# A change to a kernel

A Trainium2 kernel in Tile. Each change is traced through the code before it is run; then its result is given, and at the end why.

## The inputs

From the reference program:

~~~python
D_MODEL = 1024
BATCH = 1
SEQ = 256
DEPTH = 1
GRID_W = 64
DA_HEADS = 4
DA_HEAD_DIM = 64
DA_V_DIM = 2 * DA_HEAD_DIM
DA_WIDTH = DA_HEADS * DA_V_DIM
Q_BLOCK = 128
ROPE_THETA = 10000.0
NA_HEADS = 8
NA_HEAD_DIM = 64
NA_WIDTH = NA_HEADS * NA_HEAD_DIM
NA_KH_MAX = 8
NA_KW = 16
N_BRANCHES = 2
IN_COLS = 3 * DA_WIDTH + 3 * NA_WIDTH + N_BRANCHES * D_MODEL
IN_SPLITS = (DA_WIDTH, 2 * DA_WIDTH, 3 * DA_WIDTH,
             3 * DA_WIDTH + NA_WIDTH, 3 * DA_WIDTH + 2 * NA_WIDTH,
             3 * DA_WIDTH + 3 * NA_WIDTH)
N_EXPERTS = 32
TOP_K = 4
D_EXPERT = 1024
SWIGLU_ALPHA = 1.702
SWIGLU_LIMIT = 7.0
MOE_BLOCK = 256
LN_EPS = 1e-5
RMS_EPS = 1e-5
DEEPNORM_ALPHA = (2 * DEPTH) ** 0.25
DEEPNORM_BETA = (8 * DEPTH) ** -0.25
kernel_name = "hybrid_diffattn_natten_moe_deepnorm"
_drawn_inputs = setup_inputs
def setup_inputs(seed: int = 0) -> dict:
    key = jax.random.key(seed)
    ks = jax.random.split(key, 24)
    L = DEPTH
    f32 = jnp.float32
    def nrm(k, shape, s):
        return jax.random.normal(k, shape, f32) * s
    col_scale = jnp.concatenate([
        jnp.ones((2 * DA_WIDTH,), f32), jnp.full((DA_WIDTH,), DEEPNORM_BETA, f32),
        jnp.ones((2 * NA_WIDTH,), f32), jnp.full((NA_WIDTH,), DEEPNORM_BETA, f32),
        jnp.ones((N_BRANCHES * D_MODEL,), f32)])
    return {
        "x": nrm(ks[0], (BATCH, SEQ, D_MODEL), 1.0),
        "w_in": nrm(ks[1], (L, D_MODEL, IN_COLS), D_MODEL ** -0.5) * col_scale,
        "b_in": nrm(ks[2], (L, IN_COLS), 0.02),
        "lambda_q1": nrm(ks[3], (L, DA_HEAD_DIM), 0.1),
        "lambda_k1": nrm(ks[4], (L, DA_HEAD_DIM), 0.1),
        "lambda_q2": nrm(ks[5], (L, DA_HEAD_DIM), 0.1),
        "lambda_k2": nrm(ks[6], (L, DA_HEAD_DIM), 0.1),
        "subln_g": 1.0 + nrm(ks[7], (L, DA_V_DIM), 0.02),
        "rpb": nrm(ks[8], (L, NA_HEADS, 2 * NA_KH_MAX - 1, 2 * NA_KW - 1), 0.02),
        "w_branch_da": nrm(ks[9], (L, DA_WIDTH, D_MODEL), DA_WIDTH ** -0.5),
        "w_branch_na": nrm(ks[10], (L, NA_WIDTH, D_MODEL), NA_WIDTH ** -0.5),
        "w_out": nrm(ks[11], (L, D_MODEL, D_MODEL), D_MODEL ** -0.5) * DEEPNORM_BETA,
        "ln1_g": 1.0 + nrm(ks[12], (L, D_MODEL), 0.02),
        "ln1_b": nrm(ks[13], (L, D_MODEL), 0.02),
        "w_router": nrm(ks[14], (L, D_MODEL, N_EXPERTS), D_MODEL ** -0.5),
        "b_router": nrm(ks[15], (L, N_EXPERTS), 0.01),
        "w_mlp1": nrm(ks[16], (L, N_EXPERTS, D_MODEL, 2 * D_EXPERT), D_MODEL ** -0.5),
        "b_mlp1": nrm(ks[17], (L, N_EXPERTS, 2 * D_EXPERT), 0.02),
        "w_mlp2": nrm(ks[18], (L, N_EXPERTS, D_EXPERT, D_MODEL), D_EXPERT ** -0.5) * DEEPNORM_BETA,
        "b_mlp2": nrm(ks[19], (L, N_EXPERTS, D_MODEL), 0.02),
        "ln2_g": 1.0 + nrm(ks[20], (L, D_MODEL), 0.02),
        "ln2_b": nrm(ks[21], (L, D_MODEL), 0.02),
    }
def setup_inputs(seed=0):
    import zlib
    import numpy as np
    out = dict(_drawn_inputs(seed))
    spreads = {}
    factors = {'lambda_q1': 4.462,
     'lambda_k1': 3.372,
     'lambda_q2': 47.733,
     'subln_g': 4.156,
     'rpb': 48.772,
     'b_router': 3.014,
     'b_mlp1': 8.0,
     'b_mlp2': 6.504,
     'ln2_g': 8.718,
     'ln2_b': 8.107}
    for name, (base, spread) in spreads.items():
        noise = np.random.default_rng([zlib.crc32(name.encode()), seed]).standard_normal(out[name].shape)
        drawn = base * np.exp(spread * noise) if base else spread * noise
        out[name] = __import__('jax').numpy.asarray(drawn.astype(out[name].dtype))
    for name, factor in factors.items():
        out[name] = (out[name] * factor).astype(out[name].dtype)
    return out
~~~

## The kernel

This version passes the check below.

~~~python
import math
from contextlib import ExitStack
import concourse.bass as bass
import concourse.tile as tile
from concourse import mybir
from concourse._compat import with_exitstack
from concourse.masks import make_identity
F32 = mybir.dt.float32
F32R = mybir.dt.float32r
I32 = mybir.dt.int32
AF = mybir.ActivationFunctionType
ALU = mybir.AluOpType
AX = mybir.AxisListType
T = 256
D = 1024
NE = 32
CAP = 64
RING = 11
SPL = 4
AHEAD = (4, 7)
ALPHA = 2.0 ** 0.25
LN_EPS = 1e-5
LAM_INIT = 0.8 - 0.6 * math.exp(-0.3 * 0)
LIMIT = 7.0
SIG = 1.702
NEG = -1.0e30
@with_exitstack
def block_kernel(ctx: ExitStack, tc: tile.TileContext, x, xT, w_in, cols_in, b_v, lam_v,
                 rpbx, w_da, w_na, w_out, ln1_g, ln1_b, w_router, b_router,
                 w1, b1, w2, b2, ln2_g, ln2_b, consts, out):
    nc = tc.nc
    keep = ctx.enter_context(tc.tile_pool(name="keep", bufs=1))
    ringp = ctx.enter_context(tc.tile_pool(name="ring", bufs=RING))
    splp = ctx.enter_context(tc.tile_pool(name="spl", bufs=SPL))
    big = ctx.enter_context(tc.tile_pool(name="big", bufs=1))
    pp = ctx.enter_context(tc.tile_pool(name="pp", bufs=1, space=bass.MemoryType.PSUM))
    def act(o, i, f=AF.Copy, **kw):
        return nc.scalar.activation(o, i, f, **kw)
    def tt(o, a, b, op):
        return nc.vector.tensor_tensor(out=o, in0=a, in1=b, op=op)
    def bc(src, parts=128):
        n = src.shape[-1]
        return bass.AP(tensor=src.tensor, offset=src.offset, ap=[[0, parts], [1, n]])
    chunks = []
    for g in range(10):
        for s in range(2):
            chunks.append((w_in[s * 512:(s + 1) * 512, g * 512:(g + 1) * 512]
                           .rearrange("(k p) c -> p k c", p=128), 4))
    for half in range(2):
        for w in (w_da, w_na):
            chunks.append((w[:, half * 512:(half + 1) * 512].rearrange("(k p) c -> p k c", p=128), 4))
    for s in range(4):
        chunks.append((w_out[s * 256:(s + 1) * 256, :].rearrange("(k p) c -> p k c", p=128), 2))
    N1 = len(chunks)
    def m1c(e, c):
        return w1[e, c * 128:(c + 1) * 128, :].rearrange("(k p) c -> p k c", p=128), 1
    def m2c(e, c):
        return w2[e, c * 256:(c + 1) * 256, :].rearrange("(p k) c -> p k c", p=128), 2
    seq = []
    for e in range(NE + 1):
        if e < NE:
            seq += [("m1", e, c) for c in range(8)]
        if e:
            seq += [("m2", e - 1, c) for c in range(4)]
    for kind, e, c in seq:
        chunks.append((m1c if kind == "m1" else m2c)(e, c))
    NCH = len(chunks)
    ring = {}
    EXTRA = tuple(N1 + j for j in AHEAD)
    queue = [i for i in range(NCH) if i not in EXTRA]
    home = {}
    def spl_tile():
        return splp.tile([128, 2048], F32, name="ring2", tag="sp")
    def an_tile():
        return big.tile([128, 2048], F32, name="ring3", tag="an")
    def ring_tile():
        return ringp.tile([128, 2048], F32, name="ring")
    def feed(where=ring_tile, i=None, eng=nc.sync):
        if i is None:
            if not queue:
                return
            i = queue.pop(0)
        src, k = chunks[i]
        t = where()
        v = t.rearrange("p (k c) -> p k c", k=k)
        if i == 0:
            for j in range(4):
                eng.dma_start(v[:, j], src[:, j])
                load_x(j)
        elif i < 3:
            for j in range(2):
                eng.dma_start(v[:, 2 * j:2 * j + 2], src[:, 2 * j:2 * j + 2])
        else:
            eng.dma_start(v, src)
        ring[i] = t
        home[i] = where
    def refill(i):
        if i not in EXTRA:
            feed(home[i])
    parts = {}
    def split_tile():
        t = splp.tile([128, 2, 1024], F32R, name="sp", tag="sp")
        return t[:, 0], t[:, 1]
    def split(i):
        if i < N1 and (i, 0) not in parts:
            for u in range(2):
                s = ring[i][:, u * 1024:(u + 1) * 1024]
                ws = split_tile()
                act(ws[0], s)
                tt(ws[1], s, ws[0].bitcast(F32), ALU.subtract)
                k = chunks[i][1] // 2
                parts[i, u] = [w.rearrange("p (k c) -> p k c", k=k) for w in ws]
    def wsplit(i):
        k = chunks[i][1] // 2
        p = [parts.pop((i, u)) for u in range(2)]
        return [lambda r, cols=slice(None), n=n: p[r // k][n][:, r % k, cols] for n in range(2)]
    ident = keep.tile([128, 128], F32, name="ident")
    lstrict = keep.tile([128, 128], F32, name="lstrict")
    ones = keep.tile([128, 128], F32, name="ones")
    eps = keep.tile([128, 1], F32, name="eps")
    warm = keep.tile([128, 1], F32, name="warm")
    maskM = keep.tile([128, 2, NE], F32, name="maskM")
    gates = keep.tile([128, 2, NE], F32, name="gates")
    posm = keep.tile([128, 2, NE], F32, name="posm")
    most = keep.tile([1, 1], I32, name="most")
    wr = keep.tile([128, 8, NE], F32, name="wr")
    br = keep.tile([NE, 2], F32, name="br")
    make_identity(nc, ident)
    nc.vector.memset(ones, 1.0)
    nc.vector.memset(eps, LN_EPS)
    act(warm, eps, AF.Exp)
    nc.gpsimd.affine_select(out=lstrict, in_=ones, compare_op=ALU.is_gt, fill=0.0, base=0,
                            pattern=[[1, 128]], channel_multiplier=-1)
    def preload(f, after):
        act(warm[0:1], after, f, scale=0.0, bias=eps[0:1])
    after = {}
    def at(key, f, *a):
        after.setdefault(key, []).append((f, a))
    def run_after(key):
        for f, a in after.pop(key, ()):
            f(*a)
    p1_scope = ctx.enter_context(ExitStack())
    p1 = p1_scope.enter_context(tc.tile_pool(name="p1", bufs=1))
    xTt = big.tile([128, 8, T], F32, name="xTt", tag="an")
    col = keep.tile([128, 57], F32, name="col")
    binT, gcol, g1col, b1col = col[:, 0:40], col[:, 40:41], col[:, 41:49], col[:, 49:57]
    cst = p1.tile([128, 2 * T + 64], F32, name="cst")
    cs = cst[:, 0:2 * T].rearrange("p (a t) -> p a t", a=2)
    msk = cst[:, 2 * T:]
    lamt = p1.tile([128, 4, 64], F32, name="lamt")
    def load_x(q):
        nc.sync.dma_start(xTt[:, 2 * q:2 * q + 2],
                          xT[256 * q:256 * q + 256, :].rearrange("(k p) t -> p k t", p=128))
    p = pp.tile([128, 512], F32, name="tp", bufs=1)
    for j in range(10):
        nc.tensor.matmul(p[:, 0:128], lhsT=ones, rhs=ones, start=True, stop=True)
    bv = [p1.tile([128, 1, 512], F32, name="bv", tag="nb", bufs=3) for j in range(2)]
    for i in range(RING):
        feed()
        if i == 2:
            nc.sync.dma_start(col, cols_in)
            nc.sync.dma_start(cst, consts)
        if i == 4:
            nc.sync.dma_start(lamt.rearrange("p a b -> p (a b)"), bc(lam_v))
            for j in range(2):
                nc.sync.dma_start(bv[j][:, 0], bc(b_v[j]))
    XH = big.tile([128, 8, T], F32R, name="XH", tag="xh")
    XL = big.tile([128, 8, T], F32R, name="XL", tag="xl")
    w0 = [[w.rearrange("p (k c) -> p k c", k=2) for w in split_tile()] for u in range(2)]
    for j in range(4):
        u, r = divmod(j, 2)
        v = ring[0][:, j * 512:(j + 1) * 512]
        parts[0, u] = w0[u]
        act(w0[u][0][:, r], v)
        tt(w0[u][1][:, r], v, w0[u][0][:, r].bitcast(F32), ALU.subtract)
        s = slice(2 * j, 2 * j + 2)
        act(XH[:, s], xTt[:, s])
        tt(XL[:, s], xTt[:, s], XH[:, s].bitcast(F32), ALU.subtract)
    nlam = p1.tile([128, 1], F32, name="nlam")
    lt = p1.tile([128, 2, 64], F32, name="lt")
    ls = p1.tile([128, 2], F32, name="ls")
    def neg_lam():
        tt(lt[:, 0], lamt[:, 0], lamt[:, 1], ALU.mult)
        tt(lt[:, 1], lamt[:, 2], lamt[:, 3], ALU.mult)
        nc.vector.tensor_reduce(out=ls, in_=lt, axis=AX.X, op=ALU.add)
        act(ls, ls, AF.Exp)
        tt(nlam, ls[:, 1:2], ls[:, 0:1], ALU.subtract)
        nc.vector.tensor_scalar(nlam, nlam, -LAM_INIT, None, op0=ALU.add)
        nc.vector.tensor_scalar(gcol, gcol, 1.0 - LAM_INIT, None, op0=ALU.mult)
    qk_da = big.tile([128, 8, T], F32, name="qk_da", tag="qkd")
    qk_na = big.tile([128, 8, T], F32, name="qk_na", tag="qkn")
    vt = [big.tile([128, 2, 512], F32, name=f"v{j}") for j in range(2)]
    pj = {}
    def proj_t(i):
        g, s = divmod(i, 2)
        wh, wl = wsplit(i)
        if s == 0:
            pj[g] = pp.tile([128, 4, T], F32, name="pj", bufs=2)
        for k in range(4):
            kk = s * 4 + k
            for c in range(4):
                cc = slice(c * 128, (c + 1) * 128)
                for j, (a, b) in enumerate(((wh, XH), (wl, XH), (wh, XL))):
                    nc.tensor.matmul(pj[g][:, c], lhsT=a(k, cc), rhs=b[:, kk],
                                     start=(kk == 0 and j == 0 and c % 2 == 0),
                                     stop=(kk == 7 and j == 2), skip_group_check=True)
    def proj_v(i):
        g, s = divmod(i, 2)
        wh, wl = wsplit(i)
        if s == 0:
            pj[g] = pp.tile([128, 2, 512], F32, name="pj", bufs=2)
        for k in range(4):
            kk = s * 4 + k
            for h in range(2):
                hh = slice(h * 128, (h + 1) * 128)
                for j, (a, b) in enumerate(((XH, wh), (XH, wl), (XL, wh))):
                    nc.tensor.matmul(pj[g][:, h], lhsT=a[:, kk, hh], rhs=b(k),
                                     start=(kk == 0 and j == 0), stop=(kk == 7 and j == 2),
                                     skip_group_check=True)
    def evac_t(g, dst, f=AF.Identity):
        for c in range(4):
            act(dst[:, c], pj[g][:, c], f, bias=binT[:, 4 * g + c:4 * g + c + 1])
    def rope(dst, g):
        cb = cs[:, 0:1].to_broadcast([128, 2, T])
        for u in range(2):
            qb = p1.tile([128, 2, T], F32, name="qb", tag="pr", bufs=2)
            for c in range(2):
                act(qb[:, c], pj[g][:, 2 * u + c], AF.Identity,
                    bias=binT[:, 4 * g + 2 * u + c:4 * g + 2 * u + c + 1])
            tm = p1.tile([128, 2, T], F32, name="tm", tag="w", bufs=2)
            for r in range(4):
                a, b = 32 * r, 32 * (r ^ 1)
                tt(tm[b:b + 32], qb[a:a + 32], cs[a:a + 32, 1:2].to_broadcast([32, 2, T]), ALU.mult)
            d = dst[:, 2 * u:2 * u + 2]
            tt(d, qb, cb, ALU.mult)
            tt(d, d, tm, ALU.add)
    def evac_v(g, j):
        tt(vt[j], pj[g], bv[j].to_broadcast([128, 2, 512]), ALU.add)
    SC, W, WT = {}, {}, {}
    aTsq = big.tile([128, 2, 4, T], F32, name="aTsq", tag="nh")
    aT, sq = aTsq[:, 0], aTsq[:, 1]
    PV = {}
    def da_scores(h):
        for c in range(2):
            SC[h, c] = pp.tile([128, 2, T], F32, name="sc", bufs=2)
        for q in range(2):
            for c in range(2):
                cc = slice(c * 64, (c + 1) * 64)
                nc.tensor.matmul(SC[h, c][:, q], lhsT=qk_da[cc, h, q * 128:(q + 1) * 128],
                                 rhs=qk_da[cc, 4 + h, :], start=True, stop=True)
    def da_softmax(h):
        pr = {}
        sms = {}
        for c in range(2):
            sc = SC.pop((h, c))
            sm = sms[c] = p1.tile([128, 4, 2], F32, name="sm", bufs=4)
            nc.vector.tensor_reduce(out=sm[:, 0], in_=sc, axis=AX.X, op=ALU.max)
            nc.vector.tensor_scalar(sm[:, 1], sm[:, 0], -0.125, None, op0=ALU.mult)
            pr[c] = p1.tile([128, 2, T], F32, name="pr", bufs=2)
            for q in range(2):
                act(pr[c][:, q], sc[:, q], AF.Exp, bias=sm[:, 1, q:q + 1], scale=0.125,
                    accum_out=sm[:, 2, q:q + 1])
            nc.vector.reciprocal(out=sm[:, 3], in_=sm[:, 2])
        W[h] = p1.tile([128, 2, T], F32, name="w", bufs=2)
        for q in range(2):
            nc.vector.tensor_scalar(pr[1][:, q], pr[1][:, q], sms[1][:, 3, q:q + 1], nlam,
                                    op0=ALU.mult, op1=ALU.mult)
            nc.vector.scalar_tensor_tensor(out=W[h][:, q], in0=pr[0][:, q], scalar=sms[0][:, 3, q:q + 1],
                                           in1=pr[1][:, q], op0=ALU.mult, op1=ALU.add)
    def w_transpose(key):
        w = W.pop(key)
        tp = pp.tile([128, 2, T], F32, name="tp", bufs=1)
        for q in range(2):
            for k in range(2):
                nc.tensor.transpose(tp[:, k, q * 128:(q + 1) * 128], w[:, q, k * 128:(k + 1) * 128], ident)
        WT[key] = p1.tile([128, 2, T], F32, name="wt", bufs=2)
        act(WT[key], tp)
    def da_pv(h):
        wt = WT.pop(h)
        pv = pp.tile([128, T], F32, name="pv", bufs=1)
        for k in range(2):
            nc.tensor.matmul(pv, lhsT=vt[0][:, k, h * 128:(h + 1) * 128], rhs=wt[:, k],
                             start=(k == 0), stop=(k == 1))
        act(aT[:, h], pv)
        act(sq[:, h], aT[:, h], AF.Square)
    AA = big.tile([128, 2, 4, T], F32R, name="AA", tag="an")
    AH, AL = AA[:, 0], AA[:, 1]
    def da_norm(u):
        hh = slice(2 * u, 2 * u + 2)
        ms = pp.tile([128, 2, T], F32, name="tp", bufs=1)
        nc.tensor.matmul(ms, lhsT=ones, rhs=sq[:, hh], start=True, stop=True)
        rs = p1.tile([128, 2, T], F32, name="tm", tag="w", bufs=2)
        act(rs, ms, AF.Sqrt, scale=1.0 / 128.0, bias=eps)
        nc.vector.reciprocal(out=rs, in_=rs)
        nc.vector.scalar_tensor_tensor(out=rs, in0=aT[:, hh], scalar=gcol, in1=rs,
                                       op0=ALU.mult, op1=ALU.mult)
        act(AH[:, hh], rs)
        tt(AL[:, hh], rs, AH[:, hh].bitcast(F32), ALU.subtract)
    NB = {}
    def na_bias(h):
        NB[h] = p1.tile([128, 2, T], F32, name="nb", bufs=3)
        nc.sync.dma_start(NB[h], rpbx[h].rearrange("(q p) k -> p q k", p=128))
        v = NB[h].rearrange("p q (r c) -> p (q r) c", c=64)
        nc.gpsimd.tensor_tensor(out=v, in0=v, in1=msk[:, None, :].to_broadcast([128, 8, 64]), op=ALU.add)
    def na_scores(h):
        rr = slice((h % 2) * 64, (h % 2) * 64 + 64)
        SC["n", h] = pp.tile([128, 2, T], F32, name="sc", bufs=2)
        for q in range(2):
            nc.tensor.matmul(SC["n", h][:, q], lhsT=qk_na[rr, h // 2, q * 128:(q + 1) * 128],
                             rhs=qk_na[rr, 4 + h // 2, :], start=True, stop=True)
    def na_softmax(h):
        sc = SC.pop(("n", h))
        nb = NB.pop(h)
        s = p1.tile([128, 2, T], F32, name="pr", bufs=2)
        nc.vector.scalar_tensor_tensor(out=s, in0=sc, scalar=0.125, in1=nb, op0=ALU.mult, op1=ALU.add)
        sm = p1.tile([128, 4, 2], F32, name="sm", bufs=4)
        nc.vector.tensor_reduce(out=sm[:, 0], in_=s, axis=AX.X, op=ALU.max)
        nc.vector.tensor_scalar(sm[:, 1], sm[:, 0], -1.0, None, op0=ALU.mult)
        w = p1.tile([128, 2, T], F32, name="w", bufs=2)
        W["n", h] = w
        for q in range(2):
            act(w[:, q], s[:, q], AF.Exp, bias=sm[:, 1, q:q + 1], accum_out=sm[:, 2, q:q + 1])
        nc.vector.reciprocal(out=sm[:, 3], in_=sm[:, 2])
        for q in range(2):
            nc.vector.tensor_scalar(w[:, q], w[:, q], sm[:, 3, q:q + 1], None, op0=ALU.mult)
    NN = []
    def na_alloc():
        n = big.tile([128, 2, 4, T], F32R, name="NN", tag="nh")
        NN.extend((n[:, 0], n[:, 1]))
    def na_pv(h):
        wt = WT.pop(("n", h))
        r = (h % 2) * 64
        if h % 2 == 0:
            PV["n"] = pp.tile([128, T], F32, name="pv", bufs=1)
        pv = PV["n"]
        for k in range(2):
            nc.tensor.matmul(pv[r:r + 64], lhsT=vt[1][:, k, h * 64:(h + 1) * 64], rhs=wt[:, k],
                             start=(k == 0), stop=(k == 1), skip_group_check=True)
        if h % 2 == 1:
            act(NN[0][:, h // 2], pv)
            tt(NN[1][:, h // 2], pv, NN[0][:, h // 2].bitcast(F32), ALU.subtract)
    G = {}
    YB = {}
    MT = {}
    def gate_alloc(n):
        G[n] = big.tile([128, 8, T], F32, name="gate" + n, tag={"a": "qkd", "b": "qkn"}[n])
    def gate(n, g, half, f):
        evac_t(g, G[n][:, 4 * half:4 * half + 4], f)
    def branch(i):
        half, n = divmod(i - 20, 2)
        wh, wl = wsplit(i)
        h_, l_ = ((AH, AL), NN)[n]
        y = pp.tile([128, 4, T], F32, name="pj", bufs=2)
        YB[half, n] = y
        for c in range(4):
            cc = slice(c * 128, (c + 1) * 128)
            for k in range(4):
                for j, (a, b) in enumerate(((wh, h_), (wl, h_), (wh, l_))):
                    nc.tensor.matmul(y[:, c], lhsT=a(k, cc), rhs=b[:, k],
                                     start=(k == 0 and j == 0 and c % 2 == 0),
                                     stop=(k == 3 and j == 2), skip_group_check=True)
    def gate_a(half):
        y = YB[half, 0]
        for u in range(2):
            g = slice(4 * half + 2 * u, 4 * half + 2 * u + 2)
            tt(G["a"][:, g], G["a"][:, g], y[:, 2 * u:2 * u + 2], ALU.mult)
    def merge(half):
        y = YB[half, 1]
        if half == 0:
            MT["h"] = big.tile([128, 8, T], F32R, name="MH", tag="xh")
            MT["l"] = big.tile([128, 8, T], F32R, name="ML", tag="xl")
        gb = G["b"]
        for u in range(2):
            g = slice(4 * half + 2 * u, 4 * half + 2 * u + 2)
            tt(gb[:, g], gb[:, g], y[:, 2 * u:2 * u + 2], ALU.mult)
            tt(gb[:, g], gb[:, g], G["a"][:, g], ALU.add)
            act(MT["h"][:, g], gb[:, g])
            tt(MT["l"][:, g], gb[:, g], MT["h"][:, g].bitcast(F32), ALU.subtract)
    OUT = {}
    def outproj(steps):
        ws = {s: wsplit(24 + s) for s in steps}
        if 0 in steps:
            for t in range(2):
                for h in range(2):
                    nm = ("sc", "sc", "tp", "pv")[2 * t + h]
                    OUT[t, h] = pp.tile([128, 512], F32, name=nm, bufs=2 if nm == "sc" else 1)
        for t in range(2):
            tk = slice(t * 128, (t + 1) * 128)
            for h in range(2):
                hs = slice(h * 512, (h + 1) * 512)
                for s in steps:
                    wh, wl = ws[s]
                    for k in range(2):
                        kk = 2 * s + k
                        for j, (a, b) in enumerate(((MT["h"], wh), (MT["h"], wl), (MT["l"], wh))):
                            nc.tensor.matmul(OUT[t, h], lhsT=a[:, kk, tk], rhs=b(k, hs),
                                             start=(kk == 0 and j == 0), stop=(kk == 7 and j == 2),
                                             skip_group_check=True)
    late = {}
    def late_loads():
        late["x"] = big.tile([128, 2, D], F32, name="xres", tag="an")
        nc.sync.dma_start(late["x"], x.rearrange("(q p) d -> p q d", p=128))
        for nm, src in (("g", ln1_g), ("b", ln1_b)):
            late[nm] = big.tile([128, D], F32, name="ln" + nm, tag="v" + str(int(nm == "b")))
            nc.sync.dma_start(late[nm], bc(src))
    def router_loads():
        nc.sync.dma_start(wr, w_router.rearrange("(k p) e -> p k e", p=128))
        nc.sync.dma_start(br[:, 0:1], b_router.rearrange("(e o) -> e o", o=1))
    def router_fold():
        p = pp.tile([128, 512], F32, name="tp", bufs=1)
        for k in range(8):
            nc.tensor.matmul(p[:NE, 0:1], lhsT=wr[:, k], rhs=b1col[:, k:k + 1], start=(k == 0), stop=(k == 7))
        tt(br[:, 1:2], br[:, 0:1], p[:NE, 0:1], ALU.add)
        tt(wr, wr, g1col.rearrange("p (k o) -> p k o", o=1).to_broadcast([128, 8, NE]), ALU.mult)
    at(2, rope, qk_da[:, 0:4], 0)
    at(5, neg_lam)
    at(4, rope, qk_da[:, 4:8], 1)
    at(6, evac_v, 2, 0)
    for h in range(4):
        at(6 + h, da_scores, h)
        at(6 + h, da_softmax, h)
        at(7 + h, w_transpose, h)
        at(8 + h, da_pv, h)
    at(8, evac_t, 3, qk_na[:, 0:4])
    at(10, evac_t, 4, qk_na[:, 4:8])
    at(12, evac_v, 5, 1)
    at(12, da_norm, 0)
    at(12, da_norm, 1)
    at(12, na_alloc)
    for h, i in enumerate((11, 12, 13, 14, 14, 15, 16, 16)):
        at(i - 2, na_bias, h)
        at(i, na_scores, h)
        at(i, na_softmax, h)
        at(i + 1, w_transpose, ("n", h))
        at(i + 2, na_pv, h)
    at(13, gate_alloc, "a")
    at(14, gate, "a", 6, 0, AF.Identity)
    at(16, gate, "a", 7, 1, AF.Identity)
    at(17, gate_alloc, "b")
    at(18, lambda: act(G["a"], G["a"], AF.Sigmoid))
    at(18, gate, "b", 8, 0, AF.Sigmoid)
    at(20, gate, "b", 9, 1, AF.Sigmoid)
    at(21, gate_a, 0)
    at(21, merge, 0)
    at(23, gate_a, 1)
    at(23, merge, 1)
    at(20, router_loads)
    at(22, router_fold)
    at(23, late_loads)
    at(23, lambda: preload(AF.Sqrt, G["b"][0:1, 7, 0:1]))
    for i in range(N1):
        if i + 1 < N1:
            split(i + 1)
        if i < 20:
            (proj_v if i // 2 in (2, 5) else proj_t)(i)
        elif i < 24:
            branch(i)
        elif i < 26:
            outproj((i - 24,))
        elif i == 27:
            outproj((2, 3))
        refill(i)
        if i == N1 - 1:
            for j in range(SPL):
                feed(spl_tile)
        run_after(i)
        if i == 18:
            p1_scope.close()
            p2 = ctx.enter_context(tc.tile_pool(name="p2", bufs=1))
            extra_scope = ctx.enter_context(ExitStack())
            extra = extra_scope.enter_context(tc.tile_pool(name="extra", bufs=len(EXTRA)))
            for j in EXTRA:
                feed(lambda: extra.tile([128, 2048], F32, name="extra"), j, nc.gpsimd)
    slot = p2.tile([128, CAP], F32, name="slot")
    slotp = p2.tile([128, 1], F32, name="slotp")
    stack = p2.tile([128, NE], F32R, name="stack")
    for j in range(2):
        nc.gpsimd.iota(slotp[j * CAP:(j + 1) * CAP], pattern=[[0, 1]], base=1, channel_multiplier=1,
                       allow_small_or_imprecise_dtypes=True)
    for j in range(3):
        nc.vector.tensor_copy(stack[j * NE:(j + 1) * NE], ident[:NE, :NE])
    alid = p2.tile([128, 128], F32, name="alid")
    nc.gpsimd.iota(slot, pattern=[[1, CAP]], base=1, channel_multiplier=0,
                   allow_small_or_imprecise_dtypes=True)
    nc.gpsimd.tensor_scalar(alid, ident, ALPHA, None, op0=ALU.mult)
    order = ctx.enter_context(ExitStack())
    order.enter_context(tc.manual_schedule())
    xs1 = [big.tile([128, 2, D], F32R, name=f"x1{j}", tag=("qkd", "qkn")[j]) for j in range(2)]
    x1 = big.tile([128, 2, D], F32, name="x1", tag="nh")
    xn = late["x"]
    st = [keep.tile([128, 2, 6], F32, name="bnst", bufs=2) for t in range(2)]
    mv = [keep.tile([128, 4], F32, name="bnmv", bufs=2) for t in range(2)]
    def cut(h):
        return slice(h * 512, (h + 1) * 512)
    def residual(t, h):
        v = x1[:, t, cut(h)]
        nc.vector.scalar_tensor_tensor(out=v, in0=xn[:, t, cut(h)], scalar=ALPHA, in1=OUT[t, h],
                                       op0=ALU.mult, op1=ALU.add)
        nc.vector.bn_stats(out=st[t][:, h, :], in_=v)
    def normal(t):
        m = mv[t]
        nc.vector.bn_aggr(out=m[:, 0:2], in_=st[t])
        act(m[:, 2:3], m[:, 1:2], AF.Sqrt, bias=eps)
        nc.vector.reciprocal(out=m[:, 3:4], in_=m[:, 2:3])
        for h in range(2):
            nc.vector.tensor_scalar(xn[:, t, cut(h)], x1[:, t, cut(h)], m[:, 0:1], m[:, 3:4],
                                    op0=ALU.subtract, op1=ALU.mult)
    def affine(t, h, eng=nc.vector):
        v = x1[:, t, cut(h)]
        eng.tensor_tensor(out=v, in0=xn[:, t, cut(h)], in1=late["g"][:, cut(h)], op=ALU.mult)
        eng.tensor_tensor(out=v, in0=v, in1=late["b"][:, cut(h)], op=ALU.add)
    x1T = big.tile([128, 8, T], F32, name="x1T", tag="xh")
    lgs = {}
    def x1_high(t, h):
        act(xs1[0][:, t, cut(h)], x1[:, t, cut(h)])
    def x1_low(t, h):
        tt(xs1[1][:, t, cut(h)], x1[:, t, cut(h)], xs1[0][:, t, cut(h)].bitcast(F32), ALU.subtract)
    def turn(t):
        pt = [pp.tile([128, 4, 128], F32, name="sc", bufs=2) for u in range(2)]
        for u in range(2):
            for k in range(4):
                nc.tensor.transpose(pt[u][:, k], xn[:, t, (4 * u + k) * 128:(4 * u + k + 1) * 128], ident)
            act(x1T[:, 4 * u:4 * u + 4, t * 128:(t + 1) * 128], pt[u])
    def logits(t):
        pl = pp.tile([128, 512], F32, name="tp", bufs=1)
        for k in range(8):
            nc.tensor.matmul(pl[:NE, 0:128], lhsT=wr[:, k], rhs=x1T[:, k, t * 128:(t + 1) * 128],
                             start=(k == 0), stop=(k == 7))
        lt_ = keep.tile([NE, 128], F32, name="lgT", bufs=1)
        act(lt_, pl[:NE, 0:128], AF.Identity, bias=br[:, 1:2])
        lgs[t] = lt_
    def logits_rows(t):
        p = pp.tile([128, 512], F32, name="pv", bufs=1)
        nc.tensor.transpose(p[:, 0:NE], lgs[t], ident[:NE, :NE])
        lgs[t] = p
    def choose(t):
        pl = lgs[t][:, 0:NE]
        m8 = keep.tile([128, 8], F32, name="m8", bufs=2)
        nc.vector.max(out=m8, in_=pl)
        nm = keep.tile([128, 2], F32, name="nm", bufs=2)
        lr = keep.tile([128, NE], F32, name="lr", bufs=2)
        top = keep.tile([128, 8], F32, name="top", bufs=2)
        nc.vector.memset(top[:, 4:8], -3.0e38)
        nc.vector.tensor_copy(top[:, 0:4], m8[:, 0:4])
        nc.vector.match_replace(out=lr, in_to_replace=top, in_values=pl, imm_value=-3.4e38)
        tt(maskM[:, t], lr, pl, ALU.not_equal)
        lg = keep.tile([128, NE], F32, name="lg", bufs=2)
        nc.vector.tensor_copy(lg, pl)
        nc.vector.tensor_scalar(nm[:, 0:1], m8[:, 0:1], -1.0, None, op0=ALU.mult)
        lgs[t] = lg, nm
    PC = {}
    def count(t):
        PC[t] = pp.tile([128, 512], F32, name="sc", bufs=2)
        if t == 1:
            nc.tensor.matmul(PC[t][:, 0:NE], lhsT=ones, rhs=maskM[:, 0], start=True, stop=False)
        nc.tensor.matmul(PC[t][:, 0:NE], lhsT=lstrict, rhs=maskM[:, t], start=(t == 0), stop=True)
    def place(t):
        nc.vector.scalar_tensor_tensor(out=posm[:, t], in0=PC[t][:, 0:NE], scalar=1.0, in1=maskM[:, t],
                                       op0=ALU.add, op1=ALU.mult)
    def softmax_gates():
        for t in range(2):
            lg, nm = lgs[t]
            ex = keep.tile([128, NE], F32, name="ex", bufs=2)
            act(ex, lg, AF.Exp, bias=nm[:, 0:1])
            nc.vector.scalar_tensor_tensor(out=ex, in0=ex, scalar=1.0, in1=maskM[:, t], op0=ALU.mult,
                                           op1=ALU.mult, accum_out=nm[:, 1:2])
            nc.vector.reciprocal(out=nm[:, 1:2], in_=nm[:, 1:2])
            nc.vector.tensor_scalar(gates[:, t], ex, nm[:, 1:2], None, op0=ALU.mult)
            if t == 1:
                preload(AF.Sigmoid, ex[0:1, 0:1])
        pn = pp.tile([128, 512], F32, name="pv", bufs=1)
        for t in range(2):
            nc.tensor.matmul(pn[0:1, 0:NE], lhsT=ones[:, 0:1], rhs=maskM[:, t], start=(t == 0), stop=(t == 1))
        cmax = keep.tile([1, 1], F32, name="cmax")
        nc.vector.tensor_reduce(out=cmax, in_=pn[0:1, 0:NE], axis=AX.X, op=ALU.max)
        nc.vector.tensor_copy(most, cmax)
    P, XS, HP, HS, OP, AS, GT, GS = {}, {}, {}, {}, {}, {}, {}, {}
    def gather_alloc(g):
        P[g] = p2.tile([128, 2, 4, CAP], F32R, name="P", bufs=2)
        XS[g] = big.tile([128, 8, 4, CAP], F32, name="XS", tag=("xh", "xl")[g % 2])
    def pick(g, ts=slice(0, 2)):
        v = posm[:, ts, 4 * g:4 * g + 4].rearrange("p t (e o) -> p t e o", o=1)
        n = slot.rearrange("p (o u c) -> p o u c", o=1, u=1)
        shape = [128, v.shape[1], 4, CAP]
        return tt(P[g][:, ts], n.to_broadcast(shape), v.to_broadcast(shape), ALU.is_equal)
    def gather_mm(g, k):
        px = pp.tile([128, 4, CAP], F32, name="pv" if k % 2 else "tp", bufs=1)
        for j in range(2):
            for t in range(2):
                nc.tensor.matmul(px, lhsT=xs1[j][:, t, k * 128:(k + 1) * 128], rhs=P[g][:, t],
                                 start=(j + t == 0), stop=(j + t == 2))
        act(XS[g][:, k], px)
    rows = p2.tile([128, 512], F32R, name="rows")
    def token_rows():
        z = p2.tile([128, 2, 3, NE], F32, name="z")
        hi = z[:, :, 0].bitcast(F32R)
        nc.vector.tensor_copy(hi, gates)
        tt(z[:, :, 1], gates, z[:, :, 0], ALU.subtract)
        nc.vector.tensor_copy(z[:, :, 2], posm)
        nc.vector.memset(rows[0:64, 256:512].bitcast(F32), 0.0)
        nc.vector.memset(rows[64:96, 0:256].bitcast(F32), 0.0)
        return z
    def token_rows_turn(z):
        p = pp.tile([128, 2, 128], F32, name="pv", bufs=1)
        for t in range(2):
            nc.tensor.transpose(p[0:96, t], z[:, t].rearrange("p a e -> p (a e)"), ident)
        v = p.rearrange("p t n -> p (t n)")
        act(rows[0:64, 0:256], v[0:64])
        act(rows[64:96, 256:512], v[64:96])
    def onehot(e):
        p = pp.tile([128, 512], F32, name="pv", bufs=1)
        nc.tensor.matmul(p, lhsT=stack[0:96, e:e + 1].to_broadcast([96, 128]), rhs=rows[0:96], start=True, stop=True)
        GT[e] = p2b.tile([128, 256], F32R, name="GT", bufs=2)
        nc.vector.tensor_scalar(GT[e], p[:, 256:512], slotp[:, 0:1], None, op0=ALU.is_equal)
        GS[e] = keep.tile([128, 1], F32, name="GS", bufs=3)
        w = p2b.tile([128, 4 * CAP], F32, name="as", bufs=2)
        nc.vector.scalar_tensor_tensor(out=w, in0=GT[e].bitcast(F32), scalar=1.0, in1=p[:, 0:256], op0=ALU.mult,
                                       op1=ALU.mult, accum_out=GS[e])
    bT = []
    def bias_load():
        bT.append(big.tile([NE, 2048], F32, name="b1r", tag="xl"))
        nc.gpsimd.dma_start(bT[0], b1)
    def bias_turn():
        v = bT.pop().rearrange("e (h j p k s) -> e h s k j p", h=2, j=2, k=2, s=2)
        p = pp.tile([128, 2, 2, 2, 2, NE], F32, name="tp", bufs=1)
        for h in range(2):
            for s in range(2):
                for k in range(2):
                    for j in range(2):
                        nc.tensor.transpose(p[:, h, s, k, j], v[:, h, s, k, j], ident[:NE, :NE])
        bT.append(p2.tile([128, 2, 8, NE], F32, name="bT", bufs=1))
        act(bT[0], p.rearrange("p h s k j e -> p h (s k j) e"))
    def m1(i, e, c):
        if c == 0:
            for h in range(2):
                HP[h] = pp.tile([128, 512], F32, name="sc", bufs=2)
        for h in range(2):
            for j in range(2):
                n = h * 1024 + j * 512
                ins = nc.tensor.matmul(HP[h][j * CAP:(j + 1) * CAP], lhsT=XS[e // 4][:, c, e % 4],
                                       rhs=ring[i][:, n:n + 512], start=(c == 0), stop=(c == 7),
                                       skip_group_check=True)
        refill(i)
        if c == 7:
            HS[e] = big.tile([128, 2, 512], F32, name="hs", tag=f"v{e % 2}")
            act(HS[e][:, 0], HP[0])
            nc.vector.tensor_copy(HS[e][:, 1], HP[1])
        return ins
    def activate(e):
        AS[e] = p2b.tile([128, 4, 2, CAP], F32, name="AS", bufs=2)
        w = []
        for h in range(2):
            v = HS[e][:, h].rearrange("q (p k s) -> q s k p", k=2, s=2)
            p = pp.tile([128, 2, 2, 128], F32, name="sc", bufs=2)
            for s in range(2):
                for k in range(2):
                    nc.tensor.transpose(p[:, s, k], v[:, s, k], ident)
            gl = p2b.tile([128, 2, 4 * CAP], F32, name="gl", bufs=2)
            b = bT[0][:, h, :, e:e + 1].to_broadcast([128, 8, CAP])
            tt(gl.rearrange("p s (k c) -> p (s k) c", c=CAP), p.rearrange("p s k (j c) -> p (s k j) c", c=CAP), b,
               ALU.add)
            g, l = gl[:, 0], gl[:, 1]
            s = p2b.tile([128, 4 * CAP], F32, name="as", bufs=2)
            nc.vector.tensor_scalar(g, g, LIMIT, None, op0=ALU.min)
            act(s, g, AF.Sigmoid, scale=SIG)
            nc.vector.tensor_scalar(l, l, -LIMIT, LIMIT, op0=ALU.max, op1=ALU.min)
            w.append((g, l, s))
        for h in range(2):
            g, l, s = w[h]
            nc.vector.scalar_tensor_tensor(out=g, in0=l, scalar=1.0, in1=g, op0=ALU.add, op1=ALU.mult)
            a = AS[e][:, 2 * h:2 * h + 2].rearrange("p j k c -> p k j c")
            tt(a, g.rearrange("p (k j c) -> p k j c", k=2, j=2), s.rearrange("p (k j c) -> p k j c", k=2, j=2),
               ALU.mult)
        if e == NE - 1:
            preload(AF.Sqrt, s[0:1, 0:1])
    def m2(i, e, c):
        if c == 0:
            OP[e] = pp.tile([128, 512], F32, name="tp", bufs=1)
        for k in range(2):
            for j in range(2):
                n = k * 1024 + j * 512
                nc.tensor.matmul(OP[e][j * CAP:(j + 1) * CAP], lhsT=AS[e][:, c, k], rhs=ring[i][:, n:n + 512],
                                 start=(c + k == 0), stop=(c == 3 and k == 1), skip_group_check=True)
        refill(i)
        if c == 3:
            gate_o(e)
    OHL = {}
    def gate_o(e):
        oh = p2b.tile([128, 512], F32R, name="oh", bufs=1)
        ol = p2b.tile([128, 512], F32R, name="ol", bufs=1)
        act(oh, OP[e], scale=GS[e])
        nc.vector.scalar_tensor_tensor(out=ol, in0=OP[e], scalar=GS[e], in1=oh.bitcast(F32),
                                       op0=ALU.mult, op1=ALU.subtract)
        OHL[e] = oh, ol
    def combine(e):
        for w in OHL[e]:
            for t in range(2):
                for j in range(2):
                    r = slice(j * CAP, (j + 1) * CAP)
                    nc.tensor.matmul(Y[t][:, j], lhsT=GT[e][r, t * 128:(t + 1) * 128], rhs=w[r], start=False, stop=False,
                                     skip_group_check=True)
    def y_start(t, h):
        nc.tensor.matmul(Y[t][:, h], lhsT=alid, rhs=x1[:, t, cut(h)], start=True, stop=False, skip_group_check=True)
    yb = []
    def y_bias_load():
        yb.append(big.tile([64, D], F32, name="b2t", tag="v1"))
        for j in range(2):
            nc.gpsimd.dma_start(yb[0][j * NE:(j + 1) * NE], b2)
    def y_bias(h):
        bh = p2b.tile([64, 512], F32R, name="bh", tag="oh", bufs=1)
        bl = p2b.tile([64, 512], F32R, name="bl", tag="ol", bufs=1)
        act(bh, yb[0][:, cut(h)])
        tt(bl, yb[0][:, cut(h)], bh.bitcast(F32), ALU.subtract)
        for t in range(2):
            for w in bh, bl:
                nc.tensor.matmul(Y[t][:, h], lhsT=rows[0:64, t * 128:(t + 1) * 128], rhs=w, start=False, stop=False,
                                 skip_group_check=True)
    lnt = [None]
    def load_ln2():
        lnt[0] = big.tile([128, 2, D], F32, name="ln2", tag="nh")
        for j, src in enumerate((ln2_g, ln2_b)):
            nc.gpsimd.dma_start(lnt[0][0:1, j], bc(src, 1))
    def spread_ln2(j, h):
        p = pp.tile([128, 512], F32, name="pv", bufs=1)
        nc.tensor.matmul(p, lhsT=ones[0:1], rhs=lnt[0][0:1, j, cut(h)], start=True, stop=True)
        act(lnt[0][:, j, cut(h)], p)
    def row_stats(h):
        for t in range(2):
            nc.vector.bn_stats(out=st[t][:, h, :], in_=Y[t][:, h])
    for e in range(NE):
        if e:
            at(("m1", e, 2), onehot, e)
            at(("m2", e - 1, 0), activate, e)
        at(("m1", e + 2, 1) if e + 2 < NE else ("m2", e + 1, 1) if e + 1 < NE else ("m2", e, 3), combine, e)
        g = e // 4 + 1
        if g < NE // 4:
            if e % 4 == 0:
                at(("m1", e, 1), gather_alloc, g)
                at(("m1", e, 1), pick, g)
            for k in range(2):
                at(("m1", e, 5), gather_mm, g, 2 * (e % 4) + k)
    late_z = []
    def gates_late():
        preload(AF.Exp, mv[1][0:1, 2:3])
        softmax_gates()
        late_z.append(token_rows())
    at(("m1", 0, 2), gates_late)
    at(("m1", 0, 4), lambda: token_rows_turn(late_z[0]))
    at(("m1", 0, 7), onehot, 0)
    at(("m1", 0, 7), activate, 0)
    at(("m1", 0, 7), y_bias_load)
    at(("m1", 1, 4), y_bias, 0)
    at(("m1", 1, 6), y_bias, 1)
    at(("m1", NE // 2, 0), load_ln2)
    for j in range(2):
        for h in range(2):
            at(("m1", NE // 2 + 1 + j, 3 + h), spread_ln2, j, h)
    at(("m2", NE - 1, 3), row_stats, 0)
    Y = [pp.tile([128, 2, 512], F32, name="pj", bufs=2) for t in range(2)]
    residual(0, 0)
    residual(0, 1)
    normal(0)
    residual(1, 0)
    affine(0, 0)
    affine(0, 1, nc.gpsimd)
    residual(1, 1)
    bias_load()
    turn(0)
    normal(1)
    x1_high(0, 0)
    logits(0)
    y_start(0, 0)
    affine(1, 0)
    affine(1, 1, nc.gpsimd)
    turn(1)
    logits_rows(0)
    choose(0)
    x1_high(0, 1)
    y_start(0, 1)
    x1_high(1, 0)
    logits(1)
    count(0)
    feed(an_tile)
    logits_rows(1)
    x1_low(0, 0)
    gather_alloc(0)
    place(0)
    pick(0, slice(0, 1))
    bias_turn()
    choose(1)
    count(1)
    x1_low(1, 0)
    place(1)
    pick(0, slice(1, 2))
    y_start(1, 0)
    x1_high(1, 1)
    for k in range(4):
        gather_mm(0, k)
    x1_low(0, 1)
    x1_low(1, 1)
    m1(N1, *seq[0][1:])
    y_start(1, 1)
    for k in range(4, 6):
        gather_mm(0, k)
    m1(N1 + 1, *seq[1][1:])
    for k in range(6, 8):
        gather_mm(0, k)
    for j, (kind, e, c) in enumerate(seq):
        if j > 1:
            (m1 if kind == "m1" else m2)(N1 + j, e, c)
            if N1 + j == EXTRA[-1]:
                extra_scope.close()
                p2b = ctx.enter_context(tc.tile_pool(name="p2b", bufs=1))
        run_after((kind, e, c))
    order.close()
    assert not after
    def rest(e, cols):
        for j in range(2):
            pos = p2b.tile([128, 128], F32, name="rpos", tag="as", bufs=2)
            nc.gpsimd.iota(pos, pattern=[[1, 128]], base=CAP + 1 + 128 * j, channel_multiplier=0,
                           allow_small_or_imprecise_dtypes=True)
            oh = p2b.tile([128, 2, 128], F32, name="roh", tag="gl", bufs=2)
            og = p2b.tile([128, 2, 128], F32, name="rog", tag="gl", bufs=2)
            for t in range(2):
                nc.vector.tensor_scalar(oh[:, t], pos, cols[:, 0, t, 0:1], None, op0=ALU.is_equal)
                nc.vector.tensor_scalar(og[:, t], pos, cols[:, 0, t, 0:1], cols[:, 1, t, 0:1],
                                        op0=ALU.is_equal, op1=ALU.mult)
            gt = p2b.tile([128, 2, 128], F32, name="rgt", tag="GT", bufs=2)
            p = pp.tile([128, 2, 128], F32, name="pv", bufs=1)
            for t in range(2):
                nc.tensor.transpose(p[:, t], og[:, t], ident)
            act(gt, p)
            xg = big.tile([128, 8, 128], F32, name="rxg", tag="v0")
            for u in range(2):
                p = pp.tile([128, 4, 128], F32, name="sc", bufs=2)
                for k in range(4):
                    kk = 4 * u + k
                    for n in range(4):
                        v = xs1[n // 2][:, n % 2, kk * 128:(kk + 1) * 128].bitcast(F32)
                        nc.tensor.matmul(p[:, k], lhsT=v, rhs=oh[:, n % 2], start=(n == 0), stop=(n == 3))
                act(xg[:, 4 * u:4 * u + 4], p)
            aT = big.tile([128, 8, 128], F32, name="raT", tag="v1")
            def load(src, q):
                w = []
                for u in range(2):
                    w.append(ringp.tile([128, 4, 512], F32, name="rw", tag="ring"))
                    nc.sync.dma_start(w[u], src[bass.ds(e, 1), u * 512:(u + 1) * 512, q * 512:(q + 1) * 512]
                                      .rearrange("o (k p) c -> p (o k) c", p=128))
                return w
            for q in range(4):
                w = load(w1, q)
                p = pp.tile([128, 512], F32, name="tp", bufs=1)
                for k in range(8):
                    nc.tensor.matmul(p, lhsT=xg[:, k], rhs=w[k // 4][:, k % 4], start=(k == 0), stop=(k == 7))
                hb = p2b.tile([128, 256, 2], F32, name="rh", tag="oh", bufs=1)
                src = b1[bass.ds(e, 1), q * 512:(q + 1) * 512]
                nc.sync.dma_start(hb.rearrange("p a b -> p (a b)"), src.to_broadcast([128, 512]))
                tt(hb, hb, p.rearrange("p (a b) -> p a b", b=2), ALU.add)
                g = p2b.tile([128, 2, 256], F32, name="rg", tag="ol", bufs=1)
                nc.vector.tensor_scalar(g[:, 0], hb[:, :, 0], LIMIT, None, op0=ALU.min)
                nc.vector.tensor_scalar(hb[:, :, 1], hb[:, :, 1], -LIMIT, LIMIT, op0=ALU.max, op1=ALU.min)
                act(g[:, 1], g[:, 0], AF.Sigmoid, scale=SIG)
                nc.vector.scalar_tensor_tensor(out=g[:, 0], in0=hb[:, :, 1], scalar=1.0, in1=g[:, 0],
                                               op0=ALU.add, op1=ALU.mult)
                tt(g[:, 0], g[:, 0], g[:, 1], ALU.mult)
                p = pp.tile([128, 2, 128], F32, name="pv", bufs=1)
                for u in range(2):
                    nc.tensor.transpose(p[:, u], g[:, 0, u * 128:(u + 1) * 128], ident)
                act(aT[:, 2 * q:2 * q + 2], p)
            for h in range(2):
                w = load(w2, h)
                p = pp.tile([128, 512], F32, name="tp", bufs=1)
                for k in range(8):
                    nc.tensor.matmul(p, lhsT=aT[:, k], rhs=w[k // 4][:, k % 4], start=(k == 0), stop=(k == 7))
                o = p2b.tile([128, 512], F32, name="ro", tag="oh", bufs=1)
                act(o, p)
                for t in range(2):
                    nc.tensor.matmul(Y[t][:, h], lhsT=gt[:, t], rhs=o, start=False, stop=False, skip_group_check=True)
    n_most = nc.values_load(most[0:1, 0:1], min_val=0, max_val=T)
    with tc.If(n_most > CAP):
        cols = p2.tile([128, 2, 2, NE + 1], F32, name="rcols", tag="P", bufs=2)
        nxt = p2.tile([128, 2, 2, NE + 1], F32, name="rnext", tag="P", bufs=2)
        nc.vector.memset(cols, 0.0)
        nc.vector.memset(nxt, 0.0)
        nc.vector.tensor_copy(cols[:, 0, :, 0:NE], posm)
        nc.vector.tensor_copy(cols[:, 1, :, 0:NE], gates)
        with tc.For_i(0, NE, 1) as er:
            rest(er, cols)
            nc.vector.tensor_copy(nxt[:, :, :, 0:NE], cols[:, :, :, 1:NE + 1])
            nc.vector.tensor_copy(cols, nxt)
        row_stats(0)
    fin = big.tile([128, 2, D], F32, name="fin", tag="qkd")
    row_stats(1)
    for t in range(2):
        m = mv[t]
        nc.vector.bn_aggr(out=m[:, 0:2], in_=st[t])
        act(m[:, 2:3], m[:, 1:2], AF.Sqrt, bias=eps)
        nc.vector.reciprocal(out=m[:, 3:4], in_=m[:, 2:3])
    nmr = keep.tile([128, 1], F32, name="nmr")
    nc.vector.scalar_tensor_tensor(out=nmr, in0=mv[1][:, 0:1], scalar=-1.0, in1=mv[1][:, 3:4],
                                   op0=ALU.mult, op1=ALU.mult)
    for t, h in ((1, 1), (0, 0), (0, 1), (1, 0)):
        v, y, m = fin[:, t, cut(h)], Y[t][:, h], mv[t]
        g, b = [lnt[0][:, j, cut(h)] for j in range(2)]
        if (t, h) == (1, 1):
            act(v, y, AF.Identity, scale=m[:, 3:4], bias=nmr)
            nc.gpsimd.tensor_tensor(out=v, in0=v, in1=g, op=ALU.mult)
            nc.gpsimd.tensor_tensor(out=v, in0=v, in1=b, op=ALU.add)
        else:
            nc.vector.scalar_tensor_tensor(out=v, in0=y, scalar=m[:, 0:1], in1=g, op0=ALU.subtract, op1=ALU.mult)
            nc.vector.scalar_tensor_tensor(out=v, in0=v, scalar=m[:, 3:4], in1=b, op0=ALU.mult, op1=ALU.add)
        (nc.sync, nc.scalar)[h].dma_start(out[t * 128:(t + 1) * 128, cut(h)], v)
def layouts(inp):
    import numpy as np
    a = {k: np.asarray(v) for k, v in inp.items()}
    f = np.float32
    r = {}
    r["x"] = a["x"][0]
    r["xT"] = np.ascontiguousarray(a["x"][0].T)
    r["w_in"] = a["w_in"][0]
    b = a["b_in"][0]
    r["cols_in"] = np.concatenate([b.reshape(40, 128), a["subln_g"], a["ln1_g"].reshape(8, 128),
                                  a["ln1_b"].reshape(8, 128)]).T
    r["b_v"] = np.stack([b[1024:1536], b[2560:3072]])
    r["lam_v"] = np.concatenate([a[k][0] for k in ("lambda_q1", "lambda_k1", "lambda_q2", "lambda_k2")])
    q = np.arange(T)
    row = q[None, :] // 64 - q[:, None] // 64 + 7
    col = np.clip(q[None, :] % 64 - q[:, None] % 64 + 15, 0, 30)
    r["rpbx"] = np.ascontiguousarray(a["rpb"][0][:, row, col])
    r["w_da"] = a["w_branch_da"][0]
    r["w_na"] = a["w_branch_na"][0]
    r["w_out"] = a["w_out"][0]
    r["ln1_g"], r["ln1_b"] = a["ln1_g"][0], a["ln1_b"][0]
    r["w_router"], r["b_router"] = a["w_router"][0], a["b_router"][0]
    r["w1"], r["b1"] = a["w_mlp1"][0], a["b_mlp1"][0]
    r["w2"], r["b2"] = a["w_mlp2"][0], a["b_mlp2"][0]
    r["ln2_g"], r["ln2_b"] = a["ln2_g"][0], a["ln2_b"][0]
    inv = f(10000.0) ** (-np.arange(0, 64, 2, dtype=f) / f(64))
    ang = (np.arange(T, dtype=f)[:, None] * inv[None, :].astype(f)).astype(f)
    ang = np.concatenate([ang, ang], 1).T
    cos, sin = np.cos(ang.astype(np.float64)), np.sin(ang.astype(np.float64))
    sin[32:] *= -1.0
    c = np.arange(64)
    s0 = np.clip(c - 8, 0, 48)[:, None]
    m = np.where((c[None, :] >= s0) & (c[None, :] < s0 + 16), 0.0, NEG)
    r["consts"] = np.concatenate([np.concatenate([v, v]) for v in (cos, sin, m)], 1).astype(f)
    return r
def kernel(**inputs):
    import numpy as np
    import concourse.bacc as bacc
    from concourse.bass_utils import run_bass_kernel_spmd
    nc = bacc.Bacc("TRN2", target_bir_lowering=False, num_devices=1)
    arrays, args = {}, []
    for name, v in layouts(inputs).items():
        v = np.ascontiguousarray(v)
        arrays[f"in_{name}_dram"] = v
        args.append(nc.dram_tensor(f"in_{name}_dram", v.shape, mybir.dt.from_np(v.dtype),
                                   kind="ExternalInput").ap())
    o = nc.dram_tensor("out_0_dram", (T, D), F32, kind="ExternalOutput").ap()
    with tile.TileContext(nc) as tc:
        block_kernel(tc, *args, o)
    r = run_bass_kernel_spmd(nc, [arrays], core_ids=[0])
    return r.results[0]["out_0_dram"].reshape(1, T, D)
~~~

## The check

Each version is built for the chip and then run in the instruction-level simulator with its race detector on. The run must end, and the outputs must be finite and agree with the reference within bounds. A version can fail by a data race, a semaphore race, a deadlock, NaN or inf, wrong values, a read of memory that it has not written, or a refusal by the build. The simulator fills memory that was never written with NaN and refuses most reads of bytes that still belong to an earlier tile. Tile gives a tile its slot at its first write; tiles of one tag take their slots in the order in which the code first writes them, while other ready work may be reordered; a deadlock over slots is found when the kernel is built. The race detector takes semaphore waits and drains, with what follows from them, as order. Queue order serves between TensorE's matmuls and transposes, except in the row-tile case below; on another engine it does not order a compute instruction's write after an earlier compute instruction's read, whatever the distance. It also counts as data races, when nothing orders them, two engines on one PSUM bank and 32-partition quadrant, reads included; two matmuls from different row tiles of one tiling mode into one bank and quadrant; and two Pool instructions in which different Q7 cores both read or both write the same 16 partitions, the cores being counted from each operand's start partition. A wait on an engine's compute instruction covers its earlier compute instructions. Most reads of SBUF or PSUM bytes last written under another tensor's name are refused, padding included.

## Change 1, to the kernel above

~~~diff
--- before.py
+++ after.py
@@ -302,12 +302,14 @@
         nc.sync.dma_start(NB[h], rpbx[h].rearrange("(q p) k -> p q k", p=128))
         v = NB[h].rearrange("p q (r c) -> p (q r) c", c=64)
         nc.gpsimd.tensor_tensor(out=v, in0=v, in1=msk[:, None, :].to_broadcast([128, 8, 64]), op=ALU.add)
-    def na_scores(h):
-        rr = slice((h % 2) * 64, (h % 2) * 64 + 64)
-        SC["n", h] = pp.tile([128, 2, T], F32, name="sc", bufs=2)
+    def na_scores(p):
+        for s in range(2):
+            SC["n", 2 * p + s] = pp.tile([128, 2, T], F32, name="sc", bufs=2)
         for q in range(2):
-            nc.tensor.matmul(SC["n", h][:, q], lhsT=qk_na[rr, h // 2, q * 128:(q + 1) * 128],
-                             rhs=qk_na[rr, 4 + h // 2, :], start=True, stop=True)
+            for s in range(2):
+                rr = slice(s * 64, s * 64 + 64)
+                nc.tensor.matmul(SC["n", 2 * p + s][:, q], lhsT=qk_na[rr, p, q * 128:(q + 1) * 128],
+                                 rhs=qk_na[rr, 4 + p, :], start=True, stop=True)
     def na_softmax(h):
         sc = SC.pop(("n", h))
         nb = NB.pop(h)
@@ -327,18 +329,16 @@
     def na_alloc():
         n = big.tile([128, 2, 4, T], F32R, name="NN", tag="nh")
         NN.extend((n[:, 0], n[:, 1]))
-    def na_pv(h):
-        wt = WT.pop(("n", h))
-        r = (h % 2) * 64
-        if h % 2 == 0:
-            PV["n"] = pp.tile([128, T], F32, name="pv", bufs=1)
-        pv = PV["n"]
+    def na_pv(p):
+        wt = [WT.pop(("n", 2 * p + s)) for s in range(2)]
+        pv = pp.tile([128, T], F32, name="pv", bufs=1)
         for k in range(2):
-            nc.tensor.matmul(pv[r:r + 64], lhsT=vt[1][:, k, h * 64:(h + 1) * 64], rhs=wt[:, k],
-                             start=(k == 0), stop=(k == 1), skip_group_check=True)
-        if h % 2 == 1:
-            act(NN[0][:, h // 2], pv)
-            tt(NN[1][:, h // 2], pv, NN[0][:, h // 2].bitcast(F32), ALU.subtract)
+            for s in range(2):
+                h = 2 * p + s
+                nc.tensor.matmul(pv[s * 64:s * 64 + 64], lhsT=vt[1][:, k, h * 64:(h + 1) * 64], rhs=wt[s][:, k],
+                                 start=(k == 0), stop=(k == 1), skip_group_check=True)
+        act(NN[0][:, p], pv)
+        tt(NN[1][:, p], pv, NN[0][:, p].bitcast(F32), ALU.subtract)
     G = {}
     YB = {}
     MT = {}
@@ -427,12 +427,14 @@
     at(12, da_norm, 0)
     at(12, da_norm, 1)
     at(12, na_alloc)
-    for h, i in enumerate((11, 12, 13, 14, 14, 15, 16, 16)):
-        at(i - 2, na_bias, h)
-        at(i, na_scores, h)
-        at(i, na_softmax, h)
-        at(i + 1, w_transpose, ("n", h))
-        at(i + 2, na_pv, h)
+    for p, i in enumerate((12, 13, 15, 16)):
+        for h in (2 * p, 2 * p + 1):
+            at(i - 2, na_bias, h)
+        at(i, na_scores, p)
+        for h in (2 * p, 2 * p + 1):
+            at(i, na_softmax, h)
+            at(i + 1, w_transpose, ("n", h))
+        at(i + 2, na_pv, p)
     at(13, gate_alloc, "a")
     at(14, gate, "a", 6, 0, AF.Identity)
     at(16, gate, "a", 7, 1, AF.Identity)
~~~

### Trace

1. Hunks, in order.
 - `na_scores(h)` becomes `na_scores(p)`. It takes two `sc` tiles (PSUM, `bufs=2`) and issues four matmuls in the order q0/s0, q0/s1, q1/s0, q1/s1, reading `qk_na` rows 0–63 and 64–127.
 - `na_pv(h)` becomes `na_pv(p)`. It pops two `WT` tiles, takes one `pv` tile (`bufs=1`), interleaves the two column halves over k, then writes `NN[0][:, p]` and `NN[1][:, p]`.
 - The schedule of eight heads at (11,12,13,14,14,15,16,16) becomes four pairs at (12,13,15,16). Bias loads fall at 10, 11, 13, 14; softmaxes at 12, 13, 15, 16; transposes at 13, 14, 16, 17; `na_pv` at 14, 15, 17, 18. Tags touched: `nb` (3), `pr` (2), `w` (2), `wt` (2), `sm` (4), `tp` (1), `sc` (2), `pv` (1).

2. Scores and banks. An `sc` tile is [128, 2, 256] fp32 = 2 KiB per partition, exactly one bank. Head 2p (row tile at 0) writes only its own bank, and head 2p+1 (row tile at 64) only the other. Could two row tiles meet in one bank and quadrant? Inside a call they cannot, because `SC["n", 2 * p + s]` keeps the tiles apart. Across calls, SC2 takes the bank of SC0 or SC1 only after the softmax's `scalar_tensor_tensor(out=s, in0=sc, ...)` has read all of it, so the earlier matmuls are complete by then, whichever slot is given. Each matmul writes 256 columns with `start=True`. The second one of a bank clears written bits for the whole bank but not data, as the Trainium skill's PSUM page states; nothing accumulates there, so the q=0 half survives.

3. Operands of the scores. Original head h read `qk_na[rr, h // 2, ...]` and `qk_na[rr, 4 + h // 2, :]`. With h = 2p + s, h // 2 = p and `rr = slice(s * 64, s * 64 + 64)`, so the operands match. The writers are `evac_t(3)` at 8 and `evac_t(4)` at 10, both before the first scores at 12. `gate_alloc("b")` reuses tag `qkn` at 17 and first writes at 18, after the last scores at 16.

4. `na_pv`. Each matmul contracts over all 128 partitions of `vt[1][:, k, ...]`, so there are no separate row tiles, only column tiles at 0 and 64. The order is k0/s0 (start), k0/s1 (start), k1/s0, k1/s1. Does the second start wipe the first half's bits while its sum is open? The PSUM page gives the zero region as the bank times the written quadrants: s=0 covers quadrants 0–1 and s=1 covers quadrants 2–3. They are disjoint, so k1/s0 adds as required. The same page allows different column tiles in one bank on disjoint partitions.
 After four matmuls all 128 partitions of `pv` are written before `act(NN[0][:, p], pv)`. The following `tt` reads `NN[0]`, so the two readers of the bank are ordered by data.

5. The `nb` ring. `bv[0]` and `bv[1]` share it. `bv[0]` is last read at 6 and `bv[1]` by `at(12, evac_v, 5, 1)`.
 - At 10: NB0 takes the third slot, NB1 the slot of `bv[0]`.
 - At 11: NB2 and NB3 are called for while `bv[1]`, NB0 and NB1 are all live. No slot is free in program order.
 - At 12: `evac_v(5, 1)` frees `bv[1]`; softmax 0 and softmax 1 free NB0 and NB1.
 Can NB2 wait on something that waits on NB2? `evac_v(5, 1)` needs `pj[5]`, finished by `proj_v(11)`, plus `bv[1]` and `vt[1]`. Softmax 0 needs NB0 and scores 0. Neither reads NB2 or NB3, nor takes an `nb` slot. A stalled NB2 DMA even at the head of the SP queue holds back only loads written after it: `refill(11)` comes before `run_after(11)`, and with 11 ring slots the chunks needed for step 12 were requested much earlier. The Pool add of NB2 feeds only softmax 2 at 13. There is no cycle; the cost is delay.

6. The rest of that ring. At 13, the list order is transposes 0 and 1, scores(1), softmax 2, softmax 3, then bias 4 and 5, so NB2 and NB3 are released earlier in that list. At 14, NB6 takes the third slot and NB7 needs a fourth. It waits for softmax 4 at 15, which needs NB4, scores(2), and `pr` and `w` slots freed by softmaxes 2–3 and transposes 2–3. None of these depends on NB7. The last users, softmax 6 and 7 at 16, follow. This also closes acyclic.

7. The other tags, walked in call order.
 - `w`: `da_norm` takes two temporaries at 12, then softmax 0 and 1 write W0 and W1. At 13 transposes 0 and 1 are registered ahead of softmax 2 and 3, so both slots come back first. At 16 transposes 4 and 5 likewise precede softmax 6 and 7.
 - `wt`: WT0 and WT1 appear at 13. At 14 `na_pv(0)` is registered by p=0, ahead of transposes 2 and 3 by p=1. At 17 `na_pv(2)` precedes transposes 6 and 7. Holding two is exactly two slots.
 - `sc`: a pair needs both slots. DA scores end at 9; each NA pair is fully consumed by its two softmaxes before the next `na_scores` in the lists. `outproj` takes `sc` only at 24.
 - `pr` and `sm`: `pr` is short-lived within a softmax, and `sm` has four slots for two uses in a step.
 - `tp`: each transpose group is drained by `act(WT[key], tp)`.

8. Scope ends and names. `na_pv(3)` runs at 18, in `run_after(18)`, and `p1_scope.close()` follows, so no p1 tile is used later. `NN` has all four p slices written at 14, 15, 17, 18 and is first read by a matmul in `branch(21)`. `na_alloc` at 12 reuses tag `nh` after both `da_norm` calls read `aTsq`; the first `NN` write is at 14. The loop name `p` overwrites the outer warm-up tile variable; every nested function that uses `p` binds it locally. All `at` keys stay at or below 18, so `assert not after` holds.

9. Weighing. No operand, index or flag changes the arithmetic per head. The riskiest new access is the NB2/NB3 write called for at 11 with all three `nb` slots live. It closes on `at(12, evac_v, 5, 1)` and softmax 0 and 1, none of which needs the waiting tiles. The second risk, interleaved starts in one `pv` bank, closes on the disjoint quadrants. The forecast is that the version passes, with some residual risk in how slot waits are handled at build.

Verdict before the run: it passes the check (chance of passing: 87 in 100).

### Result

The version passed the check. It also gave the right result on a Trainium2 chip.

## Why change 1 passed

A near version deadlocked:

~~~text
DeadlockException: Deadlock detected!
Tile lnb_1947 (needed by I-1948, InstDMACopy from kernel.py::405) is waiting for a slot of tag 'v1' of pool 'big' (bufs=1); all of that tag's slots are held by v1_171.
Tile tp_1066 (needed by I-1067, InstMatmult from kernel.py::291) is waiting for a slot of tag 'tp' (without tag= or offset=, a tile's tag is its name) of pool 'pp' (bufs=1); all of that tag's slots are held by tp_1058.
Tile tm_1060 (needed by I-1061, InstActivation from kernel.py::38) is waiting for a slot of tag 'w' of pool 'p1' (bufs=2); all of that tag's slots are held by w_977, w_988.
[cut]
~~~

From that version to this one:

~~~diff
--- before.py
+++ after.py
@@ -428,5 +428,5 @@
     at(12, da_norm, 1)
     at(12, na_alloc)
-    for p, i in enumerate((11, 13, 14, 16)):
+    for p, i in enumerate((12, 13, 15, 16)):
         for h in (2 * p, 2 * p + 1):
             at(i - 2, na_bias, h)
~~~

The easiest place to break is tag `w` of pool `p1` (two slots), which `da_norm`'s `tm` shares with `W["n", h]`.

In this version the pairs start at 12. `at(12, da_norm, 0)` and `at(12, da_norm, 1)` are registered before the loop, so both norms precede the softmaxes of heads 0 and 1 in list 12. The DA `W` of head 3 is transposed at 10, so the `tm` tiles find free slots.

With 11 first in the tuple, softmaxes 0 and 1 run at 11 and fill both `w` slots, likely `w_977` and `w_988`. Their transposes sit in list 12 behind the norms. The first norm's `ms` (likely `tp_1058`) holds the one `tp` slot until `act(rs, ms, ...)` writes `tm_1060`. That write waits for a `w` slot, freed only by transposes that need `tp`, whose next claimant `tp_1066` (likely the second norm) is already waiting. `lnb_1947`, waiting on `v1_171`, is likely downstream: `na_pv` still has to read `vt[1]`.

The deciding rule is in the code and the slot statement under "The check": tiles of one tag are first written in code order. The kernel before the change put only head 0 at 11, leaving one `w` slot for the norms.

The trace in hindsight. Step 7 decided it: "`da_norm` takes two temporaries at 12, then softmax 0 and 1 write W0 and W1". It did not say that reversing that order closes a cycle through `tp`, and step 9 ranked `nb` as the riskiest access instead.

Step 8 is false in "All `at` keys stay at or below 18": the neighbourhood keys end at 18, but integer keys run to 23 (`at(23, late_loads)`) and there are `("m1", ...)` keys.

The pass settles step 5's slot doubt for this build, and the chip's right result covers the interleaved `pv` starts of step 4 for that run.

To carry over. When a schedule change makes two tiles of a two-slot tag live together, list every other tile sharing that tag and check whether one is written before their release while holding a slot, such as a single PSUM buffer, that the release needs.
